# A change to a kernel

A Trainium2 kernel in Tile for eight cores. Each change is traced through the code before it is run; then its result is given, and at the end why.

## The inputs

From the reference program:

~~~python
D_MODEL = 1024
BATCH = 1
SEQ = 512
DEPTH = 1
CHUNK = 64
MIX_WIDTH = D_MODEL
POOL_WIDTH = MIX_WIDTH // 2
POOL_WINDOWS = (2, 4, 8, 16)
POOL_GROUPS = len(POOL_WINDOWS)
POOL_GROUP_DIM = POOL_WIDTH // POOL_GROUPS
ATTN_WIDTH = MIX_WIDTH - POOL_WIDTH
HEAD_DIM = 64
N_Q_HEADS = ATTN_WIDTH // HEAD_DIM
N_KV_HEADS = 2
GQA_GROUP = N_Q_HEADS // N_KV_HEADS
KV_WIDTH = N_KV_HEADS * HEAD_DIM
WINDOW = 128
WINDOW_CHUNKS = max(1, int(round(WINDOW / CHUNK)))
IN_WIDTH = POOL_WIDTH + ATTN_WIDTH + 2 * KV_WIDTH
PEER_HEADS = 8
PEER_NKEYS = 128
PEER_EXPERTS = PEER_NKEYS * PEER_NKEYS
PEER_TOPK = 16
PEER_QDIM = 256
PEER_HALF = PEER_QDIM // 2
PEER_TOKEN_BLOCK = 128
PLE_DIM = 256
LN_EPS = 1e-5
DEEPNORM_ALPHA = (2.0 * DEPTH) ** 0.25
DEEPNORM_BETA = (8.0 * DEPTH) ** -0.25
kernel_name = "hybrid_pool_swa_peer_deepnorm"
_drawn_inputs = setup_float32
def setup_float32(seed: int = 0) -> dict:
    key = jax.random.key(0)
    ks = jax.random.split(key, 24)
    f32 = jnp.float32
    D = D_MODEL
    nrm = lambda k, shape, sc: jax.random.normal(k, shape, f32) * sc
    return {
        "x": nrm(ks[0], (BATCH, SEQ, D), 1.0),
        "p": nrm(ks[1], (DEPTH, BATCH, SEQ, PLE_DIM), 1.0),
        "ln_in_g": 1.0 + nrm(ks[2], (D,), 0.02),
        "ln_in_b": nrm(ks[3], (D,), 0.02),
        "w_in": nrm(ks[4], (DEPTH, D, IN_WIDTH), D ** -0.5),
        "pool_w": nrm(ks[5], (DEPTH, POOL_GROUPS, POOL_GROUP_DIM, POOL_GROUP_DIM), POOL_GROUP_DIM ** -0.5),
        "pool_scale": 1.0 + nrm(ks[6], (DEPTH, POOL_WIDTH), 0.02),
        "attn_sinks": nrm(ks[7], (DEPTH, N_Q_HEADS), 0.5),
        "w_o": nrm(ks[8], (DEPTH, MIX_WIDTH, D), MIX_WIDTH ** -0.5 * DEEPNORM_BETA),
        "ln1_g": 1.0 + nrm(ks[9], (DEPTH, D), 0.02),
        "ln1_b": nrm(ks[10], (DEPTH, D), 0.02),
        "peer_wq": nrm(ks[11], (DEPTH, D, PEER_HEADS * PEER_QDIM), D ** -0.5),
        "peer_subkeys": nrm(ks[12], (DEPTH, PEER_HEADS, 2, PEER_NKEYS, PEER_HALF), PEER_HALF ** -0.5),
        "peer_u": nrm(ks[13], (DEPTH, PEER_EXPERTS, D), D ** -0.5),
        "peer_v": nrm(ks[14], (DEPTH, PEER_EXPERTS, D), DEEPNORM_BETA),
        "ple_w": nrm(ks[15], (DEPTH, PLE_DIM, D), PLE_DIM ** -0.5 * DEEPNORM_BETA),
        "ple_gate_w": nrm(ks[16], (DEPTH, D, D), D ** -0.5),
        "ple_gate_b": nrm(ks[17], (DEPTH, D), 0.01),
        "ln2_g": 1.0 + nrm(ks[18], (DEPTH, D), 0.02),
        "ln2_b": nrm(ks[19], (DEPTH, D), 0.02),
    }
def setup_float32(seed=0):
    import zlib
    import numpy as np
    out = dict(_drawn_inputs(seed))
    spreads = {}
    factors = {'pool_scale': 2.742,
     'attn_sinks': 18.644,
     'ple_gate_b': 57.938,
     'ln2_g': 8.472,
     'ln2_b': 8.285}
    for name, (base, spread) in spreads.items():
        noise = np.random.default_rng([zlib.crc32(name.encode()), seed]).standard_normal(out[name].shape)
        drawn = base * np.exp(spread * noise) if base else spread * noise
        out[name] = __import__('jax').numpy.asarray(drawn.astype(out[name].dtype))
    for name, factor in factors.items():
        out[name] = (out[name] * factor).astype(out[name].dtype)
    return out
def setup_inputs():
    return {k: jnp.asarray(v).astype(jnp.bfloat16) for k, v in setup_float32(0).items()}
~~~

## The kernel

This version passes the check below.

~~~python
import ml_dtypes
import numpy as np
import concourse.bass as bass
from concourse import mybir
BF = mybir.dt.bfloat16
F32 = mybir.dt.float32
I32 = mybir.dt.int32
OP = mybir.AluOpType
AF = mybir.ActivationFunctionType
AX = mybir.AxisListType
CORES = ("core_a", "core_b", "hbm")
ALPHA = 2.0 ** 0.25
EPS = 1e-5
NC8 = 8
T = 64
D = 1024
CH = 4
TC = T // CH
def input_shard_spec():
    return {
        "p": (None, None, CORES, None),
        "peer_u": (None, CORES, None),
        "peer_v": (None, CORES, None),
    }
def _cands():
    c = [(0, j) for j in range(16)]
    c += [(i, j) for i in range(1, 4) for j in range(8)]
    c += [(i, j) for i in range(4, 8) for j in range(3)]
    c += [(i, 0) for i in range(8, 16)]
    return c
def _percore_consts():
    out = np.zeros((NC8, 128, 4 * 64 + 128), np.float32)
    q = np.arange(64)
    for c in range(NC8):
        for gi, w in enumerate((2, 4, 8, 16)):
            M = np.zeros((128, 64), np.float32)
            for t in range(64):
                gt = c * 64 + t
                cnt = min(gt + 1, w)
                for b in range(w):
                    if gt - b < 0:
                        continue
                    s = t - b
                    M[s if s >= 0 else 128 + s, t] += 1.0 / cnt
                M[t, t] -= 1.0
            out[c, :, gi * 64:(gi + 1) * 64] = M
        for j in range(1):
            for h2 in range(2):
                slope = 2.0 ** (-(2 * j + h2 + 1))
                own = -slope * np.abs(q[:, None] - np.arange(64)[None, :])
                halo = -slope * np.abs(q[:, None] - (np.arange(64)[None, :] - 64))
                if c == 0:
                    halo[:] = -1e30
                b0 = 256 + j * 128
                out[c, h2 * 64:(h2 + 1) * 64, b0:b0 + 64] = own
                out[c, h2 * 64:(h2 + 1) * 64, b0 + 64:b0 + 128] = halo
    return out.astype(ml_dtypes.bfloat16)
def kernel(tc, ins, outs):
    nc = tc.nc
    out = outs[0]
    bf = ml_dtypes.bfloat16
    selw = np.zeros((128, 135), np.float32)
    for r in range(NC8):
        for t in range(TC):
            selw[r * TC + t, 8 * t + 7] = 1.0
    eye = np.eye(128, dtype=np.float32)
    al2 = np.zeros((128, 128), np.float32)
    al2[0, 0:64] = np.float32(ALPHA).astype(bf)
    al2[1, 0:64] = np.float32(ALPHA) - al2[0, 0]
    al2[0, 64:128] = 1.0
    cb = np.concatenate([eye, selw, np.broadcast_to(np.repeat(np.arange(16), 16)[None], (128, 256)), al2], axis=1)
    pi = np.arange(128)
    grp = (pi[:, None] // 8 == pi[None, :] // 8) / float(D)
    cf = np.concatenate([eye, grp], axis=1).astype(np.float32)
    cands = _cands()
    NCAND = len(cands)
    ci = np.concatenate([np.tile(np.arange(128), 2), [16 * i + j for i, j in cands]])
    ci = np.broadcast_to(ci[None], (128, 256 + NCAND)).astype(np.int32)
    k_pc = nc.inline_tensor(_percore_consts(), name="k_pc")
    k_b = nc.inline_tensor(cb.astype(bf), name="k_b")
    k_f = nc.inline_tensor(np.ascontiguousarray(cf), name="k_f")
    k_i = nc.inline_tensor(np.ascontiguousarray(ci), name="k_i")
    groups = [list(range(8))]
    def bc(ap, axis, n):
        a = ap.unsqueeze(axis)
        shp = list(a.shape)
        shp[axis] = n
        return a.broadcast_to(shp)
    with (
        tc.sbuf_pool(name="sb", bufs=1) as sb,
        tc.psum_pool(name="mmp", bufs=3) as mmp,
        tc.psum_pool(name="bgp", bufs=3) as bgp,
        tc.psum_pool(name="trp", bufs=2) as trp,
    ):
        def st(shape, dt, name, tag=None):
            return sb.tile(shape, dt, name=name, tag=tag or name)
        def mm(shape=(128, 512), dt=F32):
            return mmp.tile(list(shape), dt, name="mm", tag="mm")
        def big(shape=(128, 512), dt=F32):
            return bgp.tile(list(shape), dt, name="big", tag="big")
        def tr(shape, dt):
            return trp.tile(list(shape), dt, name="tr", tag="tr")
        pid = nc.sync.partition_id()
        xt = st([128, D], BF, "xt", "X")
        x2 = ins["x"][0]
        nc.sync.dma_start(out=xt[0:64, :], in_=x2[bass.ds(pid * 64, 64), :])
        kb = st([128, 128 + 135 + 256 + 128], BF, "kb")
        kf = st([128, 256], F32, "kf")
        nc.scalar.dma_start(out=kb[:], in_=k_b[:, :])
        pid_a = nc.scalar.partition_id()
        nc.scalar.dma_start(out=xt[64:128, :], in_=x2[bass.ds(((pid_a + 7) % 8) * 64, 64), :])
        grow = st([128, D], BF, "grow", "bc_g")
        nc.vector.memset(grow[:], 0.0)
        nc.scalar.dma_start(out=grow[0:1, :], in_=ins["ln_in_g"][:].partition_broadcast(1))
        brow = st([128, D], BF, "brow", "bc_b")
        wz = st([128, 512], BF, "wz", "gsd0")
        nc.vector.memset(wz[:], 0.0)
        nc.vector.memset(brow[:], 0.0)
        snk = st([128, 4], BF, "snk")
        sk2 = ins["attn_sinks"][0].rearrange("(m g) -> g m", g=2)
        nc.scalar.dma_start(out=snk[0:64, :], in_=sk2[0:1, :].squeeze(0).partition_broadcast(64))
        nc.scalar.dma_start(out=snk[64:128, :], in_=sk2[1:2, :].squeeze(0).partition_broadcast(64))
        nc.scalar.dma_start(out=brow[0:2, :], in_=ins["ln_in_b"][:].partition_broadcast(2))
        idf = kf[:, 0:128]
        grp8 = kf[:, 128:256]
        idb = kb[:, 0:128]
        selw_t = kb[:, 128:263]
        iot16 = kb[:, 263:519].rearrange("p (i k) -> p i k", i=16)
        vr0 = st([16, 128], BF, "vr0")
        vr1 = st([28, 128], BF, "vr1")
        for n, (src, cnt) in enumerate([(ins["ln_in_g"][:], 8), (ins["ln_in_b"][:], 8)]):
            nc.gpsimd.dma_start(out=vr0[8 * n:8 * n + cnt, :], in_=src.rearrange("(a p) -> a p", p=128))
        for n, (src, cnt) in enumerate([(ins["ln1_g"][0], 8), (ins["ln1_b"][0], 8), (ins["ple_gate_b"][0], 8), (ins["pool_scale"][0], 4)]):
            nc.gpsimd.dma_start(out=vr1[8 * n:8 * n + cnt, :], in_=src.rearrange("(a p) -> a p", p=128))
        w_in = st([128, 8, 1280], BF, "w_in", "C0")
        wi = ins["w_in"][0].rearrange("(k p) n -> p k n", p=128)
        nc.sync.dma_start(out=w_in[:, 0:4, 512:1280], in_=wi[:, 0:4, 512:1280])
        nc.sync.dma_start(out=w_in[:, 4:8, 512:1280], in_=wi[:, 4:8, 512:1280])
        pc = st([128, 768], BF, "pc")
        pc0 = pc[:, 0:384]
        nc.sync.dma_start(out=pc0, in_=k_pc[bass.ds(pid, 1), :, :].squeeze(0))
        pm = pc[:, 0:256].rearrange("p (g t) -> p g t", g=4)
        abias = pc[:, 256:768].rearrange("p (j k) -> p j k", j=4)
        pw = st([128, 4, 128], BF, "pw")
        nc.sync.dma_start(out=w_in[:, :, 0:256], in_=wi[:, :, 0:256])
        nc.sync.dma_start(out=pw[:], in_=ins["pool_w"][0].rearrange("g c d -> c g d"))
        nc.sync.dma_start(out=w_in[:, :, 256:512], in_=wi[:, :, 256:512])
        bcs = {}
        w_o = st([128, 8, D], BF, "w_o", "C1")
        wo = ins["w_o"][0]
        for k, sl in ((0, slice(0, D)), (2, slice(0, D)), (4, slice(0, D)), (6, slice(0, 512)), (6, slice(512, D))):
            nc.sync.dma_start(out=w_o[:, k:k + 2, sl], in_=wo[128 * k:128 * k + 256, sl].rearrange("(k p) n -> p k n", p=128))
        epsc = st([128, 3], F32, "epsc")
        nc.vector.memset(epsc[:], 0.0)
        nc.vector.memset(epsc[:, 1:2], EPS * (D // 8))
        mhalf = st([128, 1], F32, "mhalf")
        nc.vector.memset(mhalf[:], -0.5)
        warm = st([128, 1], F32, "warm")
        nc.scalar.activation(warm[:], mhalf[:], AF.Identity)
        h1a = [st([128, NC8, 4, T], BF, f"h1a{i}") for i in range(2)]
        gr = [st([128, NC8, 16, TC], BF, f"gr{c}") for c in range(CH)]
        rr = [st([128, D], BF, f"rr{c}") for c in range(CH)]
        fo = [st([128, D], BF, f"fo{c}") for c in range(CH - 1)]
        fol = [st([64, D], BF, f"fol{i}") for i in range(2)]
        with tc.collective(replica_groups=groups, shared_outs=[*[h[:] for h in h1a], *[g[:] for g in gr], *[r[:] for r in rr], *[f[:] for f in fo + fol]], sems=4 + 3 * CH) as cc, tc.manual_schedule():
            sems = cc.sems
            def exchange(dst, src, sem, **kw):
                inc = cc.remote_dma_broadcast_einops(dst, src, remote_sem=sem, **kw)
                cc.wait_inc(sem, inc, acquire=[dst])
            def after(inst, first):
                tc.add_manual_dep(inst.ins, first.ins.name, mybir.DependencyInfo(mybir.DependencyClass.Sync, mybir.DependencyReason.DATA), reason="hold the load")
            def layer_norm(y, lo, hi, halves, npart, name):
                stats = st([npart, len(halves), 6], F32, name + "_st")
                for i, s in enumerate(halves):
                    nc.vector.bn_stats(stats[:, i, :], s() if callable(s) else s)
                mv = st([npart, 2], F32, name + "_mv")
                nc.vector.bn_aggr(mv[:], stats[:])
                rstd = st([npart, 1], F32, name + "_rs")
                nc.vector.tensor_scalar(rstd[:], mv[:, 1:2], EPS, None, OP.add)
                nc.gpsimd.tensor_tensor(rstd[:], rstd[:], mhalf[0:npart, :], OP.pow)
                nc.vector.tensor_scalar(y[:, 512:1024], hi, mv[:, 0:1], None, OP.subtract)
                nc.scalar.mul(y[:, 512:1024], y[:, 512:1024], rstd[:])
                nc.vector.tensor_scalar(y[:, 0:512], lo, mv[:, 0:1], rstd[:], OP.subtract, OP.mult)
            def keep_warm(n):
                ps = mm()
                for _ in range(n):
                    nc.tensor.matmul(ps[:], wz[:, 0:128], wz[:], start=True, stop=True)
            nc.vector.tensor_copy(kf[:, 0:128], idb)
            keep_warm(18)
            gps = [big((64, 512)) for _ in range(2)]
            for i in range(2):
                nc.tensor.matmul(gps[i][:], kb[:, 583:647], grow[:, 512 * i:512 * i + 512], start=True, stop=True)
            vps = tr([128, 16], BF)
            nc.tensor.transpose(vps[:], vr0[:], idb[0:16, 0:16])
            vec = st([128, 44], F32, "vec")
            y0 = st([128, D], F32, "y0", "A3")
            layer_norm(y0, xt[:, 0:512], xt[:, 512:1024], [xt[:, 0:512], xt[:, 512:1024]], 128, "ln0")
            nc.vector.tensor_copy(vec[:, 0:16], vps[:])
            hT = st([128, 8, 128], BF, "hT", "eq1")
            htp = [tr([128, 4, 128], F32), tr([128, 3, 128], F32), mm((128, 1, 128))]
            for k in range(8):
                b_, i = (0, k) if k < 4 else ((2, 0) if k == 7 else (1, k - 4))
                nc.tensor.transpose(htp[b_][:, i, :], y0[:, k * 128:(k + 1) * 128], idf)
            for k in range(8):
                if k < 4 or k == 7:
                    src = htp[0][:, k, :] if k < 4 else htp[2][:, 0, :]
                    nc.vector.tensor_scalar(hT[:, k, :], src, vec[:, k:k + 1], vec[:, 8 + k:9 + k], OP.mult, OP.add)
                else:
                    nc.scalar.activation(hT[:, k, :], htp[1][:, k - 4, :], AF.Identity, scale=vec[:, k:k + 1], bias=vec[:, 8 + k:9 + k])
            hres = st([64, D], F32, "hres", "B1")
            def hres_part(i):
                sl = slice(512 * i, 512 * i + 512)
                nc.vector.scalar_tensor_tensor(hres[:, sl], y0[0:64, sl], ALPHA, gps[i][:], OP.mult, OP.mult)
            hres_part(0)
            ptok = st([128, 256], BF, "ptok")
            tri = st([128, 3, 2, 64], BF, "tri")
            id2 = st([128, 64], BF, "id2")
            mst = [st([128, 32], F32, f"mst{i}") for i in range(2)]
            for j in range(1, 4):
                nc.gpsimd.tensor_scalar(abias[:, j, :], abias[:, 0, :], 2.0 ** (-2 * j), None, OP.mult)
            uv = ins["peer_u"][0].rearrange("(a p) d -> p a d", p=128)
            uraw = [st([128, 4, D], BF, f"uraw{i}", f"A{i}") for i in range(4)]
            for i in range(4):
                nc.sync.dma_start(out=uraw[i // 2][:, 2 * (i % 2):2 * (i % 2) + 2, :], in_=uv[:, 2 * i:2 * i + 2, :])
            skr = st([128, 16, 128], BF, "skr", "S2")
            nc.sync.dma_start(out=uraw[2][:, 0:2, :], in_=uv[:, 8:10, :])
            korder = (0, 1, 4, 2, 5, 3, 6, 7)
            kps = mm((128, 128))
            qps = big((128, 4, 64))
            nc.tensor.matmul(qps[:].rearrange("p j t -> p (j t)"), wz[:, 0:128], wz[:, 0:256], start=True, stop=False)
            for i, k in enumerate(korder):
                nc.tensor.matmul(kps[:], w_in[:, k, 1024:1152], hT[:, k, :], start=(i == 0), stop=(i == 7))
                for j in range(4):
                    nc.tensor.matmul(qps[:, j, :], w_in[:, k, 512 + j * 128:640 + j * 128], hT[:, k, 0:64], start=False, stop=(i == 7 and j == 3))
            upsh = [big((128, 256)) for _ in range(2)]
            def ups_mm(i, ks):
                for k in ks:
                    nc.tensor.matmul(upsh[i][:], hT[:, k, :], w_in[:, k, 256 * i:256 * i + 256], start=(k == 0), stop=(k == 7))
            vps1 = tr([128, 28], BF)
            nc.tensor.transpose(vps1[:], vr1[:], idb[0:28, 0:28])
            ups_mm(0, range(0, 4))
            sps = mm((128, 4, 128))
            for h2 in range(2):
                hs = slice(64 * h2, 64 * h2 + 64)
                nc.tensor.matmul(sps[hs], idb[:, hs], abias, start=True, stop=False)
            kT = st([128, 2, 128], BF, "kT", "q0")
            for g in range(2):
                nc.scalar.copy(kT[0:64, g, :], kps[64 * g:64 * g + 64, :])
                nc.scalar.copy(kT[64:128, g, :], kps[64 * g:64 * g + 64, :])
            qTa = st([128, 4, 64], BF, "qTa", "q1")
            nc.vector.tensor_scalar(qTa[:], qps[:], 0.125, None, OP.mult)
            nc.vector.tensor_copy(vec[:, 16:44], vps1[:])
            hres_part(1)
            for j in range(4):
                for h2 in range(2):
                    hs = slice(64 * h2, 64 * h2 + 64)
                    nc.tensor.matmul(sps[hs, j, :], qTa[hs, j, :], kT[hs, j // 2, :], start=False, stop=(j == 3))
            nmx = st([128, 4], F32, "nmx")
            nc.vector.tensor_reduce(nmx[:], sps[:], AX.X, OP.max, negate=True)
            nsk = st([128, 4], F32, "nsk")
            nc.vector.tensor_scalar(nsk[:], snk[:], -1.0, None, OP.mult)
            nc.vector.tensor_tensor(nmx[:], nmx[:], nsk[:], OP.min)
            sd = st([128, 4], F32, "sd")
            nc.vector.tensor_tensor(sd[:], snk[:], nmx[:], OP.add)
            usb = st([128, 512], BF, "usb", "w1")
            dT = st([128, 4, 64], BF, "dT", "w0")
            mixT = st([128, 8, 64], BF, "mixT", "B0")
            dps = mm((128, 4, 64))
            yps = tr((128, 4, 64), F32)
            def pool_d(i):
                for g in (2 * i, 2 * i + 1):
                    nc.tensor.matmul(dps[:, g, :], usb[:, g * 128:(g + 1) * 128], pm[:, g, :], start=True, stop=True)
                nc.scalar.copy(dT[:, 2 * i:2 * i + 2, :], dps[:, 2 * i:2 * i + 2, :])
            def pool_y(i):
                for g in (2 * i, 2 * i + 1):
                    nc.tensor.matmul(yps[:, g, :], pw[:, g, :], dT[:, g, :], start=True, stop=True)
            ups_mm(0, range(4, 8))
            nc.scalar.copy(usb[:, 0:256], upsh[0][:])
            ups_mm(1, range(0, 2))
            pool_d(0)
            ups_mm(1, range(2, 6))
            pool_y(0)
            nc.vector.tensor_tensor(mixT[:, 0:2, :], yps[:, 0:2, :], bc(vec[:, 40:42], 2, 64), OP.mult)
            ups_mm(1, range(6, 8))
            nc.vector.tensor_copy(usb[:, 256:512], upsh[1][:])
            vps2 = mm((128, 128))
            for k in range(8):
                nc.tensor.matmul(vps2[:], hT[:, k, :], w_in[:, k, 1152:1280], start=(k == 0), stop=(k == 7))
            es = st([128, 4], F32, "es")
            ee = st([128, 4, 128], BF, "ee")
            esum = st([128, 4], F32, "esum")
            for j in range(4):
                nc.scalar.activation(ee[:, j, :], sps[:, j, :], AF.Exp, bias=nmx[:, j:j + 1], accum_out=esum[:, j:j + 1])
                if j == 0:
                    nc.scalar.activation(es[:], sd[:], AF.Exp)
            vsb = st([128, 128], BF, "vsb")
            cols = [slice(0, 512), slice(512, 1024)]
            wps = [big((64, 512)) for _ in range(2)]
            def wo_mm(i, ks, sub=slice(0, 512), last=False):
                for k in ks:
                    nc.tensor.matmul(wps[i][:, sub], mixT[:, k, :], w_o[:, k, 512 * i + sub.start:512 * i + sub.stop], start=False, stop=(last and k == ks[-1]))
            for i in range(2):
                nc.tensor.matmul(wps[i][:], kb[:, 519:583], brow[:, cols[i]], start=True, stop=False)
            for i in range(2):
                wo_mm(i, (0, 1))
            pool_d(1)
            nc.scalar.copy(vsb[:], vps2[:])
            den = st([128, 4], F32, "den")
            rec = st([128, 4], F32, "rec")
            pr = st([128, 4, 128], BF, "pr", "qT0")
            prps = tr([128, 4, 128], BF)
            for j2 in range(2):
                js = slice(2 * j2, 2 * j2 + 2)
                nc.vector.tensor_tensor(den[:, js], esum[:, js], es[:, js], OP.add)
                nc.vector.reciprocal(rec[:, js], den[:, js])
                nc.vector.tensor_tensor(pr[:, js], ee[:, js], bc(rec[:, js], 2, 128), OP.mult)
                for j in (2 * j2, 2 * j2 + 1):
                    nc.tensor.transpose(prps[:, j, :], pr[:, j, :], idb)
                if j2 == 0:
                    pool_y(1)
                    for g in (2, 3):
                        nc.scalar.mul(mixT[:, g, :], yps[:, g, :], vec[:, 40 + g:41 + g])
            prT = st([128, 4, 128], BF, "prT", "qT1")
            nc.vector.tensor_copy(prT[:], prps[:])
            for i in range(2):
                wo_mm(i, (2, 3))
            ops = big((128, 4, 64))
            for g in range(2):
                for h2 in range(2):
                    nc.tensor.matmul(ops[64 * h2:64 * h2 + 64, 2 * g:2 * g + 2, :], vsb[:, 64 * g:64 * g + 64], prT[:, 2 * g:2 * g + 2, 64 * h2:64 * h2 + 64], start=True, stop=True)
            nc.scalar.copy(mixT[:, 4:8, :], ops[:])
            r1 = hres
            for i in range(2):
                wo_mm(i, (4, 5))
            wo_mm(0, (6, 7), last=True)
            wo_mm(1, (6, 7), slice(0, 256))
            wo_mm(1, (6, 7), slice(256, 512), last=True)
            parts = [(slice(0, 512), wps[0][:]), (slice(512, 768), wps[1][:, 0:256]), (slice(768, 1024), wps[1][:, 256:512])]
            def r1_part(i):
                sl, w_ = parts[i]
                nc.vector.tensor_tensor(r1[:, sl], hres[:, sl], w_, OP.add)
                return r1[:, sl]
            def u_transpose(a, eng, pool=None, evac=True):
                ps = (pool or tr)([128, 8, 128], BF)
                for k in range(8):
                    nc.tensor.transpose(ps[:, k, :], uraw[a // 4][:, a % 4, k * 128:(k + 1) * 128], idb)
                dst = uraw[a // 4][:, a % 4, :]
                src = ps[:].rearrange("p k e -> p (k e)")
                def ev():
                    if eng is nc.scalar:
                        nc.scalar.copy(dst, src)
                    else:
                        nc.vector.tensor_copy(dst, src)
                if not evac:
                    return ev
                ev()
            u_transpose(0, nc.scalar, mm)
            ev = {1: u_transpose(1, nc.vector, mm, evac=False), 2: u_transpose(2, nc.vector, mm, evac=False)}
            y1 = st([64, D], F32, "y1", "C0")
            st1 = st([64, 3, 6], F32, "ln1_st")
            for i in range(3):
                nc.vector.bn_stats(st1[:, i, :], r1_part(i))
            mv1 = st([64, 2], F32, "ln1_mv")
            nc.vector.bn_aggr(mv1[:], st1[:])
            rs1 = st([64, 1], F32, "ln1_rs")
            nc.vector.tensor_scalar(rs1[:], mv1[:, 1:2], EPS, None, OP.add)
            nc.gpsimd.tensor_tensor(rs1[:], rs1[:], mhalf[0:64, :], OP.pow)
            nc.vector.tensor_scalar(y1[:, 512:1024], r1[:, 512:1024], mv1[:, 0:1], None, OP.subtract)
            nc.vector.tensor_scalar(y1[:, 0:512], r1[:, 0:512], mv1[:, 0:1], None, OP.subtract)
            nc.scalar.mul(y1[:, 640:1024], y1[:, 640:1024], rs1[:])
            nc.vector.tensor_scalar(y1[:, 0:640], y1[:, 0:640], rs1[:], None, OP.mult)
            ev[1]()
            h1T = st([128, 8, T], BF, "h1T")
            tl = st([128, 4, 64], F32, "tl", "eq0")
            pl = big((128, 4, 64))
            for k in range(4):
                nc.tensor.transpose(pl[:, k, :], y1[:, k * 128:(k + 1) * 128], kf[0:64, 0:64])
            ph = big((128, 4, 64))
            for k in range(4):
                nc.tensor.transpose(ph[:, k, :], y1[:, (4 + k) * 128:(5 + k) * 128], kf[0:64, 0:64])
            for a, eng, pool in ((3, nc.scalar, tr), (4, nc.scalar, tr), (5, nc.vector, big)):
                ev[a] = u_transpose(a, eng, pool, evac=False)
            nc.vector.tensor_tensor(tl[:], pl[:], bc(vec[:, 16:20], 2, 64), OP.mult)
            nc.vector.tensor_tensor(h1T[:, 0:4, :], tl[:], bc(vec[:, 24:28], 2, 64), OP.add)
            for k in range(4, 8):
                hold = nc.scalar.activation(h1T[:, k, :], ph[:, k - 4, :], AF.Identity, scale=vec[:, 16 + k:17 + k], bias=vec[:, 24 + k:25 + k])
            exchange(h1a[0][:], h1T[:, 0:4], sems[0], repeat="R p k t -> S p R k t")
            exchange(h1a[1][:], h1T[:, 4:8], sems[2 + 3 * CH], repeat="R p k t -> S p R k t")
            nc.gpsimd.memset(ptok[64:128, :], 0.0)
            nc.gpsimd.memset(tri[:], 0.0)
            nc.gpsimd.tensor_tensor(id2[:], idb[:, 0:64], idb[:, 64:128], OP.add)
            for t_ in mst:
                nc.gpsimd.memset(t_[:], 0.0)
            iotE = st([128, 128, TC], BF, "iotE")
            nc.gpsimd.iota(iotE[:], pattern=[[1, 128], [0, TC]], base=0, channel_multiplier=0, allow_small_or_imprecise_dtypes=True)
            wqv = ins["peer_wq"][0].rearrange("(k p) (hh h c) -> p k hh h c", p=128, hh=2, h=4)
            wqa = st([128, 8, 2, 256], BF, "wqa", "B0")
            wqb = st([128, 3, 8, 2, 256], BF, "wqb", "B1")
            wq = [wqa[:], wqb[:, 0], wqb[:, 1], wqb[:, 2]]
            for h in range(4):
                for hh in range(2):
                    ld = nc.sync.dma_start(out=wq[h][:, :, hh, :], in_=wqv[:, :, hh, h, :])
                    if h == 0 and hh == 0:
                        after(ld, hold)
                if h == 0:
                    ki = st([128, 256 + NCAND], I32, "ki")
                    nc.sync.dma_start(out=ki[:], in_=k_i[:, :])
                if h == 0:
                    nc.sync.dma_start(out=skr[:].rearrange("p j d -> p (j d)"), in_=ins["peer_subkeys"][0].rearrange("h s (nh j) d -> (h s nh) (j d)", j=16))
                if h == 1:
                    nc.sync.dma_start(out=uraw[2][:, 2:4, :], in_=uv[:, 10:12, :])
            for nm, src in [("ln1_g", ins["ln1_g"][0]), ("ln1_b", ins["ln1_b"][0])]:
                t_ = st([64, D], BF, "bc_" + nm, "bc" + nm[-2:])
                nc.sync.dma_start(out=t_[:], in_=src.partition_broadcast(64))
                bcs[nm] = t_
            nc.sync.dma_start(out=ptok[0:64, :], in_=ins["p"][0, 0])
            nc.sync.dma_start(out=uraw[3][:], in_=uv[:, 12:16, :])
            vv = ins["peer_v"][0].rearrange("(a p) d -> p a d", p=128)
            vt01 = st([128, 8, D], BF, "vt01", "C0")
            nc.sync.dma_start(out=vt01[:, 0:4], in_=vv[:, 0:4, :])
            nc.sync.dma_start(out=vt01[:, 4:8], in_=vv[:, 4:8, :])
            for a in (2, 3, 5, 4):
                ev[a]()
            nc.sync.dma_start(out=kf[:, 128:256], in_=k_f[:, 128:256])
            skT = st([128, 16, 128], BF, "skT")
            skv = skT[:].rearrange("d a b -> d (a b)").rearrange("d (p j) -> d j p", j=16)
            def sk_transpose(q4, eng, pool):
                ps = pool([128, 8, 128], BF)
                for k in range(8):
                    nc.tensor.transpose(ps[:, k, :], skr[:, q4 * 8 + k, :], idb)
                if eng is nc.scalar:
                    nc.scalar.copy(skv[:, q4 * 8:q4 * 8 + 8, :], ps[:])
                else:
                    nc.vector.tensor_copy(skv[:, q4 * 8:q4 * 8 + 8, :], ps[:])
            for a, eng, pool in ((6, nc.vector, mm), (7, nc.scalar, mm), (8, nc.vector, mm), (9, nc.vector, tr)):
                u_transpose(a, eng, pool)
            h1r = st([64, D], F32, "h1r")
            nc.gpsimd.tensor_tensor(h1r[:], y1[:], bcs["ln1_g"][:], OP.mult)
            nc.gpsimd.tensor_tensor(h1r[:], h1r[:], bcs["ln1_b"][:], OP.add)
            ga = st([128, 16, CH, NC8, TC], BF, "ga", "C1")
            def u_half(a, ps, hf):
                for k in range(4):
                    kk = hf * 4 + k
                    nc.tensor.matmul(ps[:].rearrange("p (r t) -> p r t", r=8), uraw[a // 4][:, a % 4, kk * 128:(kk + 1) * 128], h1a[hf][:, :, k, :], start=(kk == 0), stop=(kk == 7))
            def u_fin(a, ps):
                nc.scalar.activation(ga[:, a], ps[:].rearrange("p (r c t) -> p c r t", r=8, c=CH), AF.Gelu)
            def u_stage(a):
                ps = big()
                u_half(a, ps, 0)
                u_half(a, ps, 1)
                u_fin(a, ps)
            sE = st([128, 4, 2, 128], F32, "sE", "SE")
            s2 = st([128, 4, 2, 128], F32, "s2", "S2")
            v16 = st([128, 4, 2, 16], F32, "v16")
            def scores(h4):
                ps = mm((128, 4, 64))
                for m in range(4):
                    for k in range(8):
                        nc.tensor.matmul(ps[:, m, :], wq[h4][:, k, m // 2, (m % 2) * 128:(m % 2) * 128 + 128], h1T[:, k, :], start=(k == 0), stop=(k == 7))
                qT = st([128, 2, 4, 64], BF, f"qT{h4}", f"qT{h4 % 2}")
                nc.scalar.copy(qT[:, 0], ps[:])
                nc.vector.tensor_tensor(qT[:, 1], ps[:], qT[:, 0], OP.subtract)
                return qT
            def scores2(h0, *qTs):
                sss = []
                for h4, qT in enumerate(qTs, h0):
                    ss = mm((128, 2, 128))
                    sss.append(ss)
                    for hh in range(2):
                        for p_ in range(2):
                            for i in range(2):
                                nc.tensor.matmul(ss[hh * 64:hh * 64 + 64, p_, :], qT[:, i, hh * 2 + p_, :], skT[:, (hh * 4 + h4) * 2 + p_, :], start=(i == 0), stop=(i == 1))
                for h4, ss in enumerate(sss, h0):
                    first16(h4, ss)
            def first16(h4, ss):
                nc.vector.scalar_tensor_tensor(sE[:, h4].bitcast(I32), ss[:].bitcast(I32), -128, ki[:, 0:256].rearrange("p (a n) -> p a n", a=2), OP.bitwise_and, OP.bitwise_or)
                for p_ in range(2):
                    nc.vector.max(v16[:, h4, p_, 0:8], sE[:, h4, p_, :])
                for p_ in range(2):
                    nc.vector.match_replace(s2[:, h4, p_, :], v16[:, h4, p_, 0:8], sE[:, h4, p_, :], -3.0e38)
                for p_ in range(2):
                    nc.vector.max(v16[:, h4, p_, 8:16], s2[:, h4, p_, :])
            ups3 = [big() for _ in range(3)]
            for a in range(3):
                u_half(a, ups3[a], 0)
            for a in range(3):
                u_half(a, ups3[a], 1)
                u_fin(a, ups3[a])
            q_ = scores(0)
            sk_transpose(0, nc.vector, tr)
            sk_transpose(1, nc.scalar, tr)
            u_stage(3)
            q1_ = scores(1)
            u_stage(4)
            scores2(0, q_, q1_)
            q_ = scores(2)
            u_transpose(10, nc.scalar)
            u_stage(5)
            scores2(2, q_)
            q_ = scores(3)
            u_transpose(11, nc.scalar)
            u_stage(6)
            scores2(3, q_)
            vt2 = st([128, 4, D], BF, "vt2", "B0")
            nc.sync.dma_start(out=vt2[:], in_=vv[:, 8:12, :])
            late = st([128, 12288], BF, "late", "B1")
            vt3 = late[:, 0:4096].rearrange("p (a d) -> p a d", a=4)
            nc.sync.dma_start(out=vt3, in_=vv[:, 12:16, :])
            oh = late[:, 4096:12288].rearrange("p (b s i t) -> p b s i t", b=2, s=2, t=TC)
            def vrows(a):
                return vt01[:, a] if a < 8 else (vt2[:, a - 8] if a < 12 else vt3[:, a - 12])
            gwv = ins["ple_gate_w"][0].rearrange("(k p) n -> p k n", p=128)
            gw = []
            for i in range(2):
                t_ = st([128, 4, D], BF, f"gw{i}", f"A{i}")
                gw.append(t_)
            cmb = st([128, 4, NCAND], F32, "cmb")
            cm2 = st([128, 4, NCAND], F32, "cm2")
            va = v16[:, :, 0, :]
            vb = v16[:, :, 1, :]
            nc.vector.tensor_tensor(cmb[:, :, 0:16], vb, va[:, :, 0:1].broadcast_to([128, 4, 16]), OP.add)
            nc.vector.tensor_tensor(cmb[:, :, 16:40].rearrange("p h (i j) -> p h i j", i=3), bc(vb[:, :, 0:8], 2, 3), bc(va[:, :, 1:4], 3, 8), OP.add)
            nc.vector.tensor_tensor(cmb[:, :, 40:52].rearrange("p h (i j) -> p h i j", i=4), bc(vb[:, :, 0:3], 2, 4), bc(va[:, :, 4:8], 3, 3), OP.add)
            nc.vector.tensor_tensor(cmb[:, :, 52:60], va[:, :, 8:16], vb[:, :, 0:1].broadcast_to([128, 4, 8]), OP.add)
            nc.vector.scalar_tensor_tensor(cmb[:].bitcast(I32), cmb[:].bitcast(I32), -256, bc(ki[:, 256:256 + NCAND], 1, 4), OP.bitwise_and, OP.bitwise_or)
            c16 = st([128, 4, 16], F32, "c16")
            sid_i = st([128, 128], I32, "sid_i")
            sid = st([128, 4, 2, 16], BF, "sid")
            nc.vector.tensor_scalar(sid_i[:], v16[:].rearrange("p a b c -> p (a b c)").bitcast(I32), 127, None, OP.bitwise_and)
            for h4 in range(4):
                nc.vector.max(c16[:, h4, 0:8], cmb[:, h4, :])
            for h4 in range(4):
                nc.vector.match_replace(cm2[:, h4, :], c16[:, h4, 0:8], cmb[:, h4, :], -3.0e38)
            for h4 in range(4):
                nc.vector.max(c16[:, h4, 8:16], cm2[:, h4, :])
            nc.vector.tensor_copy(sid[:].rearrange("p a b c -> p (a b c)"), sid_i[:])
            cd = st([128, 4, 16], F32, "cd")
            nc.vector.tensor_tensor(cd[:], c16[:], c16[:, :, 0:1].broadcast_to([128, 4, 16]), OP.subtract)
            ge = st([128, 4, 16], F32, "ge")
            cij_i = st([128, 2, 64], I32, "cij_i")
            cflat = c16[:].rearrange("p a b -> p (a b)").bitcast(I32)
            nc.vector.tensor_scalar(cij_i[:, 0, :], cflat, 255, 4, OP.bitwise_and, OP.logical_shift_right)
            nc.vector.tensor_scalar(cij_i[:, 1, :], cflat, 15, None, OP.bitwise_and)
            cij = st([128, 2, 4, 16], BF, "cij")
            nc.vector.tensor_copy(cij[:].rearrange("p s a b -> p (s a b)"), cij_i[:].rearrange("p s a -> p (s a)"))
            hrows = [(slice(64 * hh, 64 * hh + 64), hh) for hh in range(2)]
            def tri_v(sl, s_, hh):
                return tri[sl, s_, hh].rearrange("p (a b) -> p a b", a=4)
            eqs = [st([128, 4, 16, 16], BF, f"eq{s_}") for s_ in range(2)]
            for s_ in range(2):
                nc.vector.tensor_tensor(eqs[s_][:], bc(cij[:, s_], 2, 16), bc(iot16, 1, 4), OP.is_equal)
            for s_ in range(2):
                nc.vector.tensor_tensor(eqs[s_][:], eqs[s_][:], bc(sid[:, :, s_, :], 3, 16), OP.mult)
            for w in (8, 4, 2):
                for s_ in range(2):
                    nc.vector.tensor_tensor(eqs[s_][:, :, 0:w, :], eqs[s_][:, :, 0:w, :], eqs[s_][:, :, w:2 * w, :], OP.add)
            for s_ in range(2):
                for sl, hh in hrows:
                    nc.vector.tensor_tensor(tri_v(sl, s_, hh), eqs[s_][sl, :, 0, :], eqs[s_][sl, :, 1, :], OP.add)
            u_stage(7)
            u_transpose(12, nc.scalar)
            for i in range(2):
                nc.sync.dma_start(out=gw[i][:], in_=gwv[:, 4 * i:4 * i + 4, :])
            u_stage(8)
            u_transpose(13, nc.scalar)
            u_stage(9)
            u_transpose(14, nc.scalar)
            nc.scalar.activation(ge[:], cd[:], AF.Exp)
            gs = st([128, 4], F32, "gs")
            nc.vector.tensor_reduce(gs[:], ge[:], AX.X, OP.add)
            gri = st([128, 4], F32, "gri")
            nc.vector.reciprocal(gri[:], gs[:])
            for sl, hh in hrows:
                nc.vector.tensor_tensor(tri_v(sl, 2, hh), ge[sl], bc(gri[sl], 2, 16), OP.mult)
            u_stage(10)
            u_transpose(15, nc.scalar)
            pT = st([128, 2, 64], BF, "pT")
            pps = mm([128, 2, 64])
            for k in range(2):
                nc.tensor.matmul(pps[:, k, :], ptok[:, k * 128:(k + 1) * 128], idb[:, 0:64], start=True, stop=True)
            nc.vector.tensor_scalar(pT[:], pps[:], 0.5, None, OP.mult)
            def onehots(c):
                oa = oh[:, c % 2, 0]
                ob = oh[:, c % 2, 1]
                tsl = slice(c * TC, c * TC + TC)
                nc.vector.tensor_tensor(oa, iotE[:], bc(prs[:, 0, tsl], 1, 128), OP.is_equal)
                nc.vector.tensor_tensor(ob, iotE[:], bc(prs[:, 1, tsl], 1, 128), OP.is_equal)
                nc.vector.tensor_tensor(ob, ob, bc(prs[:, 2, tsl], 1, 128), OP.mult)
            gsds = {}
            def g_quad(c, q4):
                oa = oh[:, c % 2, 0]
                ob = oh[:, c % 2, 1]
                if q4 == 0:
                    gsds[c] = st([128, 128, TC], BF, f"gsd{c}", f"gsd{c % 2}")
                gsd = gsds[c]
                ps = mm((128, 4, 128))
                for tt in range(4):
                    t_ = q4 * 4 + tt
                    nc.tensor.matmul(ps[:, tt, :], ob[:, :, t_], oa[:, :, t_], start=True, stop=True)
                nc.scalar.copy(gsd[:, :, q4 * 4:q4 * 4 + 4], ps[:].rearrange("p t a -> p a t"))
                if q4 == TC // 4 - 1:
                    exchange(gr[c][:], gsd[:], sems[1 + c], rearrange="R p (S a) t -> S p R a t")
            def ga_mult(c):
                for a4 in range(4):
                    gsl = ga[:, a4 * 4:a4 * 4 + 4, c]
                    nc.vector.tensor_tensor(gsl, gsl, gr[c][:].rearrange("p r a t -> p a r t")[:, a4 * 4:a4 * 4 + 4], OP.mult)
            plw = st([128, 2, D], BF, "plw", "A2")
            ps = big()
            u_half(11, ps, 0)
            tps = mm([128, 3, 64])
            for s_ in range(3):
                nc.tensor.matmul(tps[:, s_, :], tri[:, s_].rearrange("p a b -> p (a b)"), id2[:], start=True, stop=True)
            prs = st([128, 3, 64], BF, "prs")
            nc.vector.tensor_copy(prs[:], tps[:])
            onehots(0)
            u_half(11, ps, 1)
            u_fin(11, ps)
            u_stage(12)
            u_stage(13)
            onehots(1)
            for i, a in enumerate((14, 15)):
                ps = big()
                g_quad(0, 2 * i)
                u_half(a, ps, 0)
                g_quad(0, 2 * i + 1)
                u_half(a, ps, 1)
                u_fin(a, ps)
            onehots(2)
            nc.sync.dma_start(out=plw[:], in_=ins["ple_w"][0].rearrange("(k p) n -> p k n", p=128))
            h1r2 = st([128, CH, 128], F32, "h1r2", "S2")
            for c in range(CH):
                nc.sync.dma_start(out=h1r2[:, c, :], in_=h1r[c * TC:c * TC + TC, :].rearrange("t (u n) -> t u n", u=8))
            gp = tr((128, 8, 64), F32)
            for u in range(8):
                if u in (0, 2, 4, 6):
                    g_quad(1, u // 2)
                for k in range(8):
                    nc.tensor.matmul(gp[:, u, :], gw[k // 4][:, k % 4, u * 128:u * 128 + 128], h1T[:, k, :], start=(k == 0), stop=(k == 7))
            ga_mult(0)
            onehots(3)
            pp = tr((128, 8, 64), F32)
            for u in range(8):
                for k in range(2):
                    nc.tensor.matmul(pp[:, u, :], plw[:, k, u * 128:u * 128 + 128], pT[:, k, :], start=(k == 0), stop=(k == 1))
            sgT = st([128, 64, 8], F32, "sgT", "SE")
            sgv = sgT[:].rearrange("n t u -> n u t")
            sgb = st([128, 64, 8], BF, "sgb")
            def gate():
                nc.vector.tensor_tensor(sgv, gp[:], bc(vec[:, 32:40], 2, 64), OP.add)
                nc.scalar.activation(sgT[:], sgT[:], AF.Tanh, scale=0.5)
                nc.vector.scalar_tensor_tensor(sgb[:].rearrange("n t u -> n u t"), sgv, 1.0, pp[:], OP.add, OP.mult)
            fin2 = st([128, CH, 128], F32, "fin2")
            def ple_out():
                fps = tr([128, CH, 128], BF)
                for c in range(CH):
                    nc.tensor.transpose(fps[:, c, :], sgb[:, c * TC:c * TC + TC, :], idb)
                nc.vector.scalar_tensor_tensor(fin2[:], h1r2[:], ALPHA, fps[:], OP.mult, OP.add)
            gb2 = st([128, 2, 128], BF, "gb2")
            for n, nm in enumerate(("ln2_g", "ln2_b")):
                nc.sync.dma_start(out=gb2[:, n, :], in_=ins[nm][0].partition_broadcast(TC).rearrange("t (u n) -> t u n", u=8))
            state = {}
            def v_cols(c, sl, mids={}):
                ps = big((128, sl.stop - sl.start))
                for a in range(16):
                    if a in mids:
                        mids[a]()
                    nc.tensor.matmul(ps[:], ga[:, a, c].rearrange("p r t -> p (r t)"), vrows(a)[:, sl], start=(a == 0), stop=(a == 15))
                return ps
            def fsum(c):
                if c + 1 < CH:
                    rv = rr[c][:].rearrange("p (r n) -> p r n", r=8)
                    t4 = st([128, 4, 128], F32, f"t4{c}", "gsd0")
                    nc.vector.tensor_tensor(t4[:], rv[:, 0:4], rv[:, 4:8], OP.add)
                    nc.vector.tensor_tensor(t4[:, 0:2], t4[:, 0:2], t4[:, 2:4], OP.add)
                    nc.vector.tensor_tensor(t4[:, 0], t4[:, 0], t4[:, 1], OP.add)
                    fp = t4[:, 0]
                else:
                    fp = mm((128, 128))
                    for u in range(8):
                        nc.tensor.matmul(fp[:], selw_t[:, 7 - u:135 - u], rr[c][:, u * 128:u * 128 + 128], start=(u == 0), stop=(u == 7))
                    fp = fp[:]
                w = st([128, 128], F32, f"w{c}", f"w{c % 2}")
                q = st([128, 128], F32, f"q{c}", f"q{c % 2}")
                m2 = mst[c % 2]
                nc.vector.scalar_tensor_tensor(w[:], fp, 1.0, fin2[:, c, :], OP.mult, OP.add, accum_out=m2[:, 0:1])
                if c + 1 == CH:
                    nc.scalar.mul(m2[:, 2:3], m2[:, 0:1], -1.0)
                nc.vector.scalar_tensor_tensor(q[:], w[:], 1.0, w[:], OP.mult, OP.mult, accum_out=m2[:, 1:2])
                state[c] = (w, q, m2)
            def fnorm(c):
                w, q, m2 = state[c]
                last = c + 1 == CH
                vr = st([128, 1], F32, f"vr{c}", f"vr{c % 2}")
                if last:
                    ms = mm((128, 3))
                    nc.tensor.matmul(ms[:], grp8, epsc[:], start=True, stop=False)
                    nc.tensor.matmul(ms[:], grp8, m2[:, 0:3], start=False, stop=True)
                    nc.vector.tensor_scalar(vr[:], ms[:, 0:1], ms[:, 2:3], ms[:, 1:2], OP.mult, OP.add)
                else:
                    mt = st([128, 2, 32], F32, f"mt{c}", f"mt{c % 2}")
                    mg = st([128, 4], F32, f"mg{c}", f"mg{c % 2}")
                    nc.vector.transpose(mt[:, 0], m2[:])
                    nc.vector.tensor_reduce(mg[:], mt[:, 0].rearrange("p (g u) -> p g u", u=8), AX.X, OP.add)
                    nc.vector.tensor_scalar(mt[:, 1].rearrange("p (g u) -> p g u", u=8), bc(mg[:], 2, 8), 1.0 / D, None, OP.mult)
                    ms = st([128, 32], F32, f"ms{c}", f"ms{c % 2}")
                    nc.vector.transpose(ms[:], mt[:, 1])
                    nc.vector.tensor_scalar(vr[:], ms[:, 0:1], ms[:, 0:1], ms[:, 1:2], OP.mult, OP.subtract)
                    nc.vector.tensor_scalar(vr[:], vr[:], -1.0, EPS, OP.mult, OP.add)
                nc.gpsimd.tensor_tensor(vr[:], vr[:], mhalf[:], OP.pow)
                nc.vector.scalar_tensor_tensor(q[:], w[:], ms[:, 0:1], gb2[:, 0, :], OP.subtract, OP.mult)
                ob_ = st([128, 128], BF, f"ob{c}", f"ob{c % 2}")
                nc.vector.scalar_tensor_tensor(ob_[:], q[:], vr[:], gb2[:, 1, :], OP.mult, OP.add)
                if not last:
                    exchange(fo[c][:], ob_[:], sems[1 + 2 * CH + c], repeat="R (t u) n -> S (R t) (u n)", sizes={"u": 8})
                    nc.sync.dma_start(out=out[0].rearrange("(r c t) f -> c r t f", r=8, c=CH)[c], in_=fo[c][:])
                else:
                    for i in range(2):
                        exchange(fol[i][:], ob_[64 * i:64 * i + 64, :], sems[1 + 2 * CH + c] if i else sems[3 + 3 * CH], repeat="R (t u) n -> S (R t) (u n)", sizes={"u": 8})
                        nc.sync.dma_start(out=out[0].rearrange("(r c i t) f -> c i r t f", r=8, c=CH, i=2)[c, i], in_=fol[i][:])
            for c in range(CH):
                rs = st([128, D], BF, f"rs{c}", f"eq{c % 2}")
                if c + 1 < CH:
                    ga_mult(c + 1)
                mids = {11: lambda: fsum(c - 1)}
                if c == 0:
                    mids = {4 * q + 3: (lambda q=q: g_quad(2, q)) for q in range(4)}
                ps = v_cols(c, slice(0, 512), mids)
                nc.scalar.copy(rs[:, 0:512], ps[:])
                if c + 1 < CH:
                    mids = {6: lambda: fnorm(c - 1)}
                    if c == 0:
                        mids = {3 * q + 3: (lambda q=q: g_quad(3, q)) for q in range(4)}
                        mids[1] = gate
                        mids[14] = ple_out
                    ps = v_cols(c, slice(512, 1024), mids)
                    nc.scalar.copy(rs[:, 512:1024], ps[:])
                else:
                    for sl, cp in ((slice(512, 768), nc.scalar.copy), (slice(768, 896), nc.scalar.copy), (slice(896, 1024), nc.vector.tensor_copy)):
                        ps = v_cols(c, sl, {8: lambda: fnorm(c - 1)} if sl.start == 512 else {})
                        cp(rs[:, sl], ps[:])
                        if sl.stop == 768:
                            exchange(rr[c][:, 0:768], rs[:, 0:768], sems[1 + 3 * CH], rearrange="R (S t) f -> S (R t) f")
                if c + 1 < CH:
                    exchange(rr[c][:].rearrange("p (r n) -> p r n", r=8), rs[:], sems[1 + CH + c], rearrange="R (S t) (u n) -> S (t u) R n", sizes={"u": 8})
                else:
                    exchange(rr[c][:, 768:1024], rs[:, 768:1024], sems[1 + CH + c], rearrange="R (S t) f -> S (R t) f")
            fsum(CH - 1)
            fnorm(CH - 1)
~~~

## The check

Each version is built for the chip and then run in the instruction-level simulator with its race detector on. The run must end, and the outputs must be finite and agree with the reference within bounds. A version can fail by a data race, a semaphore race, a deadlock, NaN or inf, wrong values, a read of memory that it has not written, or a refusal by the build. The simulator fills memory that was never written with NaN and refuses most reads of bytes that still belong to an earlier tile. Tile gives a tile its slot at its first write; tiles of one tag take their slots in the order in which the code first writes them, while other ready work may be reordered; a deadlock over slots is found when the kernel is built. The race detector takes semaphore waits and drains, with what follows from them, as order. Queue order serves between TensorE's matmuls and transposes, except in the row-tile case below; on another engine it does not order a compute instruction's write after an earlier compute instruction's read, whatever the distance. It also counts as data races, when nothing orders them, two engines on one PSUM bank and 32-partition quadrant, reads included; two matmuls from different row tiles of one tiling mode into one bank and quadrant; and two Pool instructions in which different Q7 cores both read or both write the same 16 partitions, the cores being counted from each operand's start partition. A wait on an engine's compute instruction covers its earlier compute instructions. Most reads of SBUF or PSUM bytes last written under another tensor's name are refused, padding included.

## Change 1, to the kernel above

~~~diff
--- before.py
+++ after.py
@@ -64,10 +64,9 @@
         for t in range(TC):
             selw[r * TC + t, 8 * t + 7] = 1.0
     eye = np.eye(128, dtype=np.float32)
-    al2 = np.zeros((128, 128), np.float32)
+    al2 = np.zeros((128, 64), np.float32)
     al2[0, 0:64] = np.float32(ALPHA).astype(bf)
     al2[1, 0:64] = np.float32(ALPHA) - al2[0, 0]
-    al2[0, 64:128] = 1.0
     cb = np.concatenate([eye, selw, np.broadcast_to(np.repeat(np.arange(16), 16)[None], (128, 256)), al2], axis=1)
     pi = np.arange(128)
     grp = (pi[:, None] // 8 == pi[None, :] // 8) / float(D)
@@ -104,14 +103,14 @@
         xt = st([128, D], BF, "xt", "X")
         x2 = ins["x"][0]
         nc.sync.dma_start(out=xt[0:64, :], in_=x2[bass.ds(pid * 64, 64), :])
-        kb = st([128, 128 + 135 + 256 + 128], BF, "kb")
+        kb = st([128, 128 + 135 + 256 + 64], BF, "kb")
         kf = st([128, 256], F32, "kf")
         nc.scalar.dma_start(out=kb[:], in_=k_b[:, :])
         pid_a = nc.scalar.partition_id()
         nc.scalar.dma_start(out=xt[64:128, :], in_=x2[bass.ds(((pid_a + 7) % 8) * 64, 64), :])
         grow = st([128, D], BF, "grow", "bc_g")
         nc.vector.memset(grow[:], 0.0)
-        nc.scalar.dma_start(out=grow[0:1, :], in_=ins["ln_in_g"][:].partition_broadcast(1))
+        nc.scalar.dma_start(out=grow[0:2, :], in_=ins["ln_in_g"][:].partition_broadcast(2))
         brow = st([128, D], BF, "brow", "bc_b")
         wz = st([128, 512], BF, "wz", "gsd0")
         nc.vector.memset(wz[:], 0.0)
@@ -189,7 +188,7 @@
             keep_warm(18)
             gps = [big((64, 512)) for _ in range(2)]
             for i in range(2):
-                nc.tensor.matmul(gps[i][:], kb[:, 583:647], grow[:, 512 * i:512 * i + 512], start=True, stop=True)
+                nc.tensor.matmul(gps[i][:], kb[:, 519:583], grow[:, 512 * i:512 * i + 512], start=True, stop=True)
             vps = tr([128, 16], BF)
             nc.tensor.transpose(vps[:], vr0[:], idb[0:16, 0:16])
             vec = st([128, 44], F32, "vec")
@@ -208,10 +207,10 @@
                 else:
                     nc.scalar.activation(hT[:, k, :], htp[1][:, k - 4, :], AF.Identity, scale=vec[:, k:k + 1], bias=vec[:, 8 + k:9 + k])
             hres = st([64, D], F32, "hres", "B1")
-            def hres_part(i):
+            def hres_part(i, eng):
                 sl = slice(512 * i, 512 * i + 512)
-                nc.vector.scalar_tensor_tensor(hres[:, sl], y0[0:64, sl], ALPHA, gps[i][:], OP.mult, OP.mult)
-            hres_part(0)
+                eng.tensor_tensor(hres[:, sl], y0[0:64, sl], gps[i][:], OP.mult)
+            hres_part(0, nc.gpsimd)
             ptok = st([128, 256], BF, "ptok")
             tri = st([128, 3, 2, 64], BF, "tri")
             id2 = st([128, 64], BF, "id2")
@@ -250,7 +249,7 @@
             qTa = st([128, 4, 64], BF, "qTa", "q1")
             nc.vector.tensor_scalar(qTa[:], qps[:], 0.125, None, OP.mult)
             nc.vector.tensor_copy(vec[:, 16:44], vps1[:])
-            hres_part(1)
+            hres_part(1, nc.vector)
             for j in range(4):
                 for h2 in range(2):
                     hs = slice(64 * h2, 64 * h2 + 64)
@@ -299,11 +298,9 @@
             def wo_mm(i, ks, sub=slice(0, 512), last=False):
                 for k in ks:
                     nc.tensor.matmul(wps[i][:, sub], mixT[:, k, :], w_o[:, k, 512 * i + sub.start:512 * i + sub.stop], start=False, stop=(last and k == ks[-1]))
+            pool_d(1)
             for i in range(2):
                 nc.tensor.matmul(wps[i][:], kb[:, 519:583], brow[:, cols[i]], start=True, stop=False)
-            for i in range(2):
-                wo_mm(i, (0, 1))
-            pool_d(1)
             nc.scalar.copy(vsb[:], vps2[:])
             den = st([128, 4], F32, "den")
             rec = st([128, 4], F32, "rec")
@@ -316,23 +313,24 @@
                 nc.vector.tensor_tensor(pr[:, js], ee[:, js], bc(rec[:, js], 2, 128), OP.mult)
                 for j in (2 * j2, 2 * j2 + 1):
                     nc.tensor.transpose(prps[:, j, :], pr[:, j, :], idb)
+                for i in range(2):
+                    wo_mm(i, (j2,))
                 if j2 == 0:
                     pool_y(1)
                     for g in (2, 3):
                         nc.scalar.mul(mixT[:, g, :], yps[:, g, :], vec[:, 40 + g:41 + g])
             prT = st([128, 4, 128], BF, "prT", "qT1")
             nc.vector.tensor_copy(prT[:], prps[:])
-            for i in range(2):
-                wo_mm(i, (2, 3))
             ops = big((128, 4, 64))
             for g in range(2):
                 for h2 in range(2):
                     nc.tensor.matmul(ops[64 * h2:64 * h2 + 64, 2 * g:2 * g + 2, :], vsb[:, 64 * g:64 * g + 64], prT[:, 2 * g:2 * g + 2, 64 * h2:64 * h2 + 64], start=True, stop=True)
+            for i in range(2):
+                wo_mm(i, (2, 3))
             nc.scalar.copy(mixT[:, 4:8, :], ops[:])
             r1 = hres
-            for i in range(2):
-                wo_mm(i, (4, 5))
-            wo_mm(0, (6, 7), last=True)
+            wo_mm(0, (4, 5, 6, 7), last=True)
+            wo_mm(1, (4, 5))
             wo_mm(1, (6, 7), slice(0, 256))
             wo_mm(1, (6, 7), slice(256, 512), last=True)
             parts = [(slice(0, 512), wps[0][:]), (slice(512, 768), wps[1][:, 0:256]), (slice(768, 1024), wps[1][:, 256:512])]
~~~

### Trace

1. Hunks in order, contents only.
 - Constants: `al2` shrinks from 128 to 64 columns, and the row-0 ones in columns 64:128 go. `cb` and `k_b` shrink with it.
 - Loads: `kb` shrinks by 64 columns. `grow` now receives `ln_in_g` in rows 0:2 instead of row 0.
 - `gps` matmuls: the stationary operand moves from `kb[:, 583:647]` to `kb[:, 519:583]`.
 - `hres_part(i, eng)`: `scalar_tensor_tensor` with ALPHA becomes `eng.tensor_tensor(hres[:, sl], y0[0:64, sl], gps[i][:], OP.mult)`. Part 0 goes to `nc.gpsimd`.
 - `hres_part(1, nc.vector)`: same call on VectorE.
 - `pool_d(1)` moves ahead of the two bias matmuls into `wps`, and `wo_mm(i, (0, 1))` leaves its place.
 - `wo_mm(i, (j2,))` enters the `j2` loop, `wo_mm(i, (2, 3))` moves after the `ops` matmuls, and the k=4..7 order changes.

2. Column widths. `eye` takes 128 columns, `selw` 135 and the repeated index 256, so `al2` starts at 519. With 64 columns, `cb` has 583. The tile `kb` is 128+135+256+64 = 583 wide, so the full DMA matches in shape. Is any column past 583 still read? The printed slices are `idb` 0:128, `selw_t` 128:263, `iot16` 263:519, and 519:583 twice. The only reader of 583:647 was the old `gps` matmul, now moved. No access goes out of bounds.

3. Values in `gps`. Rows 0 and 1 of `kb[:, 519:583]` hold bf16(ALPHA) and the residual; rows 2 to 127 hold zero. Is `grow` written in row 1? `nc.vector.memset(grow[:], 0.0)` covers all rows, then the DMA writes 0:2 with `partition_broadcast(2)`, the form `brow` uses. The product is (bf16(ALPHA) + residual)·g, which is ALPHA·g to within the residual's rounding. The old path computed `y0 * ALPHA` times 1·g. Dropping ALPHA from the elementwise step is therefore compensated, and `hres` keeps its value.

4. Operands of the new elementwise instruction. `gps = [big((64, 512)) for _ in range(2)]`, and `big` draws from `bgp`, made by `tc.psum_pool(name="bgp", bufs=3)`. So `gps[0]` is a PSUM tile of 512 fp32, one bank, on partitions 0 to 63. With `eng = nc.gpsimd`, the call is a GpSimd `tensor_tensor` with output `hres[:, 0:512]` in SBUF, first input `y0[0:64, 0:512]` in SBUF, and second input `gps[0][:]` in PSUM.

5. Is that second input legal on this engine? The Trainium skill's page on PSUM gives GpSimdE neither read nor write access, and says that a GpSimd op with a PSUM operand fails the BIR verifier with "GPSIMD Instructions cannot access PSUM". Could the engine be re-routed? Only `nc.any` leaves the choice to the scheduler; here the engine is named. Is there an SBUF copy of `gps[0]` in between? None is printed: the matmul writes `gps[i][:]` and `hres_part` reads the same tile directly. The other GpSimd `tensor_tensor` calls use `rstd`, `mhalf`, `id2`, `idb`, `y1`, `h1r`, `vr`, all from the SBUF pool `sb`. This instruction is the only one with a PSUM operand on that engine, and the suspicion stands.

6. Part 1 on VectorE: one SBUF input, `y0[0:64, 512:1024]`, and one PSUM input, `gps[1][:]`. At most one tensor input from PSUM is allowed there, and this has exactly one. The output is fp32 SBUF. Legal.

7. Slots of tag `big`, three of them. In order of first write: `gps[0]` s0, `gps[1]` s1, `qps` s2, `upsh[0]` s0, `upsh[1]` s2, since the `qTa` read of `qps` stands before `hres_part(1, ...)` on VectorE, then `wps[0]` and `wps[1]` on s0 and s1 between them, `ops` s2. `upsh[0]` needs `gps[0]`'s last reader, `hres_part(0, ...)`, which stands earlier in the code. `upsh[1]` needs the `qTa` read of `qps`, printed before `ups_mm(1, range(0, 2))`. `wps[0]` and `wps[1]` need `hres_part(1, ...)` and the `usb[:, 0:256]` copy; `ops` needs the `usb[:, 256:512]` copy. Every release precedes its claim, so the slots form no cycle.

8. `pool_d(1)` reads `usb[:, 256:512]`, written by `nc.vector.tensor_copy(usb[:, 256:512], upsh[1][:])` earlier, and writes `dps[:, 2:4, :]`, in a bank allocated already. Its ScalarE copy fills `dT[:, 2:4, :]`, which `pool_y(1)` reads later, in the `j2 == 0` branch. Writers still precede readers.

9. Accumulation into `wps`. The `start=True` bias matmuls come first for both banks. Then at j2=0: k=0 for i=0,1; at j2=1: k=1 for both. `mixT[:, 0:2, :]` was written before by the VectorE multiply. Next, after `ops`: k=2,3, with `mixT` 2 and 3 written by `nc.scalar.mul` at j2=0. Last: `wo_mm(0, (4, 5, 6, 7), last=True)` stops at k=7; `wo_mm(1, (4, 5))`, then (6, 7) over 0:256 and 256:512, with the stop on the final k=7. Each k from 0 to 7 is added once for every column. `wps[0]`, `wps[1]` and `ops` lie in three banks, so no `start` clears another group's bits.

10. Weighing. The constant refactor and the `wps` reordering hold up by steps 2, 3 and 7 to 9. The one fault is step 5: `hres_part(0, nc.gpsimd)` gives GpSimd a PSUM source, independent of any schedule, and met while building, before any run could show timing or values. The forecast is that the build refuses the kernel.

Verdict before the run: the build refuses it (chance of passing: 2 in 100).

### Result

The version was refused by the build.

~~~text
ValueError: I-238 (InstTensorTensor): ins[1], tensor 'big_197', is in PSUM, which the Pool engine (nc.gpsimd) cannot read or write, and the compiler refuses it. Issue this instruction on nc.vector or nc.scalar, or give it a tensor in SBUF
~~~

## Trying a fix

Step 5 found this fault. The message's `ins[1]`, tensor `big_197`, fits `gps[0][:]`, the second input of the Pool `tensor_tensor` that `hres_part(0, nc.gpsimd)` issues. VectorE can take it, as in step 6, without an extra copy; the folded ALPHA stays.

~~~diff
--- before.py
+++ after.py
@@ -211,5 +211,5 @@
                 sl = slice(512 * i, 512 * i + 512)
                 eng.tensor_tensor(hres[:, sl], y0[0:64, sl], gps[i][:], OP.mult)
-            hres_part(0, nc.gpsimd)
+            hres_part(0, nc.vector)
             ptok = st([128, 256], BF, "ptok")
             tri = st([128, 3, 2, 64], BF, "tri")
~~~

Part 0 becomes the same instruction form as part 1: one SBUF input, one PSUM input, an SBUF output, so the refusal goes. It stands before `upsh[0]` claims the slot of `gps[0]`, so no slot cycle arises. The refusal could have hidden a fault in the reordered `wps` group, but each k is still added once per column, after the bias matmul and after its `mixT` rows are written. A small remainder of risk is left. Chance of passing: 94 in 100.

The patched version passed the check.

The build now accepts the kernel and the whole check passes; the patched version was not run on a chip. The patch cures the fault and adds no ordering device. It gives up the move of part 0 to GpSimd, while the folded ALPHA and the new matmul order stay. Keeping that move would need a ScalarE or VectorE copy of `gps[0]` into SBUF. No hunk of the change was tested alone.

## Why change 1 failed

The rule that decides the case is that GpSimd has no access to PSUM in either direction; the Trainium skill's page on PSUM gives it, and the build enforces it. Before the change both parts were issued on `nc.vector`, each with one PSUM input, which that engine may take.

On a chip. The build refuses this version, so no program exists and nothing reaches a chip.

On a chip. The build refuses this version, so no program exists and nothing reaches a chip.

The trace in hindsight. The forecast was right. Step 5 decided it: a named engine, a PSUM operand and no SBUF copy between; step 4 had established where `gps[0]` lives. Step 5's list of the other GpSimd `tensor_tensor` operands is incomplete: it leaves out `rs1` and the two `bcs` tiles, which also come from the SBUF pool `sb`. The refusal settles only the operand. The patched version keeps the narrowed `kb`, the two-row `grow`, the moved `pool_d(1)` and the reordered `wo_mm` calls, and it passed, which supports steps 2, 3, 6, 8 and 9. It also keeps `hres_part` as the reader of both `gps` tiles at the same places in the code, so the slots of tag `big` were built without a cycle and run, with part 0 on VectorE.

To carry over. When a change moves an elementwise instruction to GpSimd or makes its engine a parameter, look up the pool of every operand: an input from a PSUM pool must first be copied to SBUF by VectorE or ScalarE and an output must go to SBUF, or the instruction must stay on an engine that can access PSUM.
